# A change to a kernel

A Trainium2 kernel in Tile. Each change is traced through the code before it is run; then its result is given, and at the end why.

## The inputs

From the reference program:

~~~python
D_MODEL = 1024
BATCH = 1
SEQ = 1024
DEPTH = 1
GRID_W = 64
NA_HEAD_DIM = 64
NA_WIDTH = D_MODEL // 2
NA_HEADS = NA_WIDTH // NA_HEAD_DIM
NA_KH = 8
NA_KW = 16
GLA_HEADS = 4
GLA_VAL_WIDTH = D_MODEL - NA_WIDTH
GLA_DV = GLA_VAL_WIDTH // GLA_HEADS
GLA_DK = GLA_DV // 2
GLA_KEY_WIDTH = GLA_HEADS * GLA_DK
GLA_GATE_RANK = 16
GLA_GATE_NORM = 16.0
GLA_CHUNK = 64
D_MIX = NA_WIDTH + GLA_VAL_WIDTH
D_FF = 4 * D_MODEL
IN_SPLITS = [NA_WIDTH, NA_WIDTH, NA_WIDTH,
             GLA_KEY_WIDTH, GLA_KEY_WIDTH, GLA_VAL_WIDTH, GLA_VAL_WIDTH,
             GLA_GATE_RANK, GLA_GATE_RANK]
D_IN = sum(IN_SPLITS)
EPS = 1e-6
kernel_name = "hybrid_natten_gla_encoder_block"
_drawn_inputs = setup_inputs
def setup_inputs(seed: int = 0) -> dict:
    key = jax.random.key(seed)
    ks = jax.random.split(key, 16)
    nrm = lambda k, shape, s: jax.random.normal(k, shape, jnp.float32) * s
    L = DEPTH
    return {
        "x": nrm(ks[0], (BATCH, SEQ, D_MODEL), 1.0),
        "ln_mix_g": 1.0 + nrm(ks[1], (L, D_MODEL), 0.02),
        "w_in": nrm(ks[2], (L, D_MODEL, D_IN), D_MODEL ** -0.5),
        "na_rpb": nrm(ks[3], (L, NA_HEADS, 2 * NA_KH - 1, 2 * NA_KW - 1), 0.02),
        "gla_gate_up_fwd": nrm(ks[4], (L, GLA_GATE_RANK, GLA_KEY_WIDTH), GLA_GATE_RANK ** -0.5),
        "gla_gate_bias_fwd": nrm(ks[5], (L, GLA_KEY_WIDTH), 0.1),
        "gla_gate_up_bwd": nrm(ks[6], (L, GLA_GATE_RANK, GLA_KEY_WIDTH), GLA_GATE_RANK ** -0.5),
        "gla_gate_bias_bwd": nrm(ks[7], (L, GLA_KEY_WIDTH), 0.1),
        "gla_norm_g": 1.0 + nrm(ks[8], (L, GLA_DV), 0.02),
        "w_out": nrm(ks[9], (L, D_MIX, D_MODEL), D_MIX ** -0.5),
        "ln_ff_g": 1.0 + nrm(ks[10], (L, D_MODEL), 0.02),
        "w_ff1": nrm(ks[11], (L, D_MODEL, D_FF), D_MODEL ** -0.5),
        "w_ff2": nrm(ks[12], (L, D_FF, D_MODEL), D_FF ** -0.5),
        "ln_final_g": 1.0 + nrm(ks[13], (D_MODEL,), 0.02),
    }
def setup_inputs(seed=0):
    import zlib
    import numpy as np
    out = dict(_drawn_inputs(seed))
    spreads = {}
    factors = {'ln_mix_g': 2.951,
     'na_rpb': 41.136,
     'gla_gate_bias_fwd': 4.035,
     'gla_gate_bias_bwd': 4.263,
     'gla_norm_g': 6.445,
     'ln_ff_g': 10.278,
     'ln_final_g': 7.498}
    for name, (base, spread) in spreads.items():
        noise = np.random.default_rng([zlib.crc32(name.encode()), seed]).standard_normal(out[name].shape)
        drawn = base * np.exp(spread * noise) if base else spread * noise
        out[name] = __import__('jax').numpy.asarray(drawn.astype(out[name].dtype))
    for name, factor in factors.items():
        out[name] = (out[name] * factor).astype(out[name].dtype)
    return out
~~~

## The kernel

This version passes the check below. Parts that the changes do not touch are left out, as marked.

~~~python
from contextlib import ExitStack
import numpy as np
import concourse.bass as bass
import concourse.tile as tile
from concourse import mybir
from concourse._compat import with_exitstack
from concourse.masks import make_identity
F32 = mybir.dt.float32
F32R = mybir.dt.float32r
U32 = mybir.dt.uint32
AF = mybir.ActivationFunctionType
ALU = mybir.AluOpType
PSUM = bass.MemoryType.PSUM
DRAM = bass.MemoryType.DRAM
P = 128
D = 1024
T = 1024
H = 512
NK = D // P
ROWS, COLS = 16, 64
NB = 8
CW = 8
NH = 8
GH = 4
CH = 64
NCH = T // CH
FF = 4096
FCH = 4
EPS = 1e-6
LNSH = 2.0 ** -44
NEG = -1.0e36
GLA_PRE = 11
GLA_MID = 7
GLA_LATE = 8
GLA_FILL = (
# ... lines 36 to 40 left out
FILL_ORDER = (('v', 0), ('r', 0), ('v', 1), ('q', 1), ('r', 1), ('v', 2), ('v', 3), ('r', 3), ('r', 2), ('n', 0))
SOON = 200
SOON_W = 100
SOON_O = 100
SOON_V = 50
NA_PRE = 8
NA_LATE = 4
NA_NEXT = 1
NA_FILL = (
# ... lines 50 to 54 left out
WARM = 8
@with_exitstack
def block_kernel(ctx, tc, xT, g_mix, w_in, w_z, rpb, na_mask, gu, gb, g_gla, sel_f, sel_b,
                 rst, w_out, g_ff, w1, w2, g_fin, out):
    nc = tc.nc
    V, S, DMA, G = nc.vector, nc.scalar, nc.sync, nc.gpsimd
    L = "left"
    R = "right"
    pool = lambda name, side, bufs=1: tc.tile_pool(name=name, bufs=bufs, side=side)
    ps = ctx.enter_context(tc.tile_pool(name="ps", bufs=2, space=PSUM))
    dr = ctx.enter_context(tc.tile_pool(name="dr", bufs=1, space=DRAM))
    cst = ctx.enter_context(pool("cst", L))
    ctx.enter_context(pool("padl", L)).tile([P, 16], F32, tag="padl", name="padl")
    stg = ctx.enter_context(pool("stg", L, 2))
    ctx.enter_context(pool("padr", R)).tile([P, 24], F32, tag="padr", name="padr")
    def bank(tag, name):
        return ps.tile([P, H], F32, tag=tag, name=name)
    ident = cst.tile([P, P], F32, tag="ident", name="ident")
    make_identity(nc, ident)
    ones = cst.tile([P, P], F32, tag="ones", name="ones")
    V.memset(ones, 1.0)
    gmix = cst.tile([P, NK], F32, tag="gmix", name="gmix")
    gff = cst.tile([P, NK], F32, tag="gff", name="gff")
    gfin = cst.tile([P, NK], F32, tag="gfin", name="gfin")
    ggla = cst.tile([P, 1], F32, tag="ggla", name="ggla")
    gbs = cst.tile([P, GH], F32, tag="gbs", name="gbs")
# ... lines 81 to 83 left out
    small = cst.tile([P, 8], F32, tag="small", name="small")
# ... lines 85 to 91 left out
        def matmul(self, *args, **kw):
            tc.keep_in_program_order(nc.tensor.matmul(*args, **kw))
        def transpose(self, *args, **kw):
            tc.keep_in_program_order(nc.tensor.transpose(*args, **kw))
    PE = Ordered()
    class Fill:
        def __init__(self):
            self.gens, self.lates = [], []
        def add(self, gen, name=None):
            self.gens.append((gen, name))
        def later(self, steps, do, name):
            self.lates.append([steps, do, name])
        def step(self):
            try:
                next(self.gens[0][0])
            except StopIteration:
                self.gens.pop(0)
                return 0
            for t in self.lates:
                t[0] -= 1
            while self.lates and self.lates[0][0] <= 0:
                self.lates.pop(0)[1]()
            return 1
        def run(self, steps=1 << 30):
            while steps > 0 and self.gens:
                steps -= self.step()
        def at(self, table, *place):
            for i in place:
                table = table[i]
            self.run(table)
        def until(self, name):
            while any(n == name for _, n in self.gens):
                self.step()
            while any(t[2] == name for t in self.lates):
                self.lates.pop(0)[1]()
    def weights(block, eng=None):
        with tc.high_priority(offset=SOON_W):
            wf = stg.tile([P, D], F32, tag="wf", name="wf")
            DMA.dma_start(wf, block)
            return split(wf, eng)
    def split(wf, eng=None, steps=1):
        wh = stg.tile([P, D], F32R, tag="wh", name="wh")
        wl = stg.tile([P, D], F32R, tag="wl", name="wl")
        for i in range(steps):
            c = slice(i * D // steps, (i + 1) * D // steps)
            S.copy(wh[:, c], wf[:, c])
            (eng or V).tensor_tensor(wl[:, c], wf[:, c], wh[:, c].bitcast(F32), op=ALU.subtract)
        return wh, wl
    def product(dst, w, xh, xl, ks=range(NK), woff=0, first=True, last=True):
        wh, wl = w
        for k in ks:
            a = wh[:, woff + k * P: woff + (k + 1) * P]
            b = wl[:, woff + k * P: woff + (k + 1) * P]
            h, l = xh(k), xl(k)
            PE.matmul(dst, a, h, start=first and k == ks[0], stop=False)
            PE.matmul(dst, a, l, start=False, stop=False)
            PE.matmul(dst, b, h, start=False, stop=last and k == ks[-1])
            yield
    def run(gen):
        for _ in gen:
            pass
    def rstd_from(v, scale, wk, tag, n, tmp=None, bufs=1, y=None, split=False):
        if y is None:
            y = wk.tile([P, n], F32, tag=tag + "y", name=tag + "y")
        t = wk.tile([P, n], F32, tag=tmp or tag + "t", name=tag + "t", bufs=bufs)
        S.activation(t, v, AF.Ln, bias=epsb, scale=scale * LNSH)
        S.activation(y, t, AF.Exp, bias=expb, scale=-0.5)
        u = wk.tile([P, n], F32, tag=tmp or tag + "u", name=tag + "u", bufs=bufs)
        if split:
            V.tensor_scalar(u, v, -0.5 * scale, -0.5 * EPS, op0=ALU.mult, op1=ALU.add)
        else:
            S.activation(u, v, AF.Identity, bias=epsn, scale=-0.5 * scale)
        S.activation(t, y, AF.Square)
        V.tensor_tensor(t, t, u, op=ALU.mult)
        V.scalar_tensor_tensor(y, t, 1.5, y, op0=ALU.add, op1=ALU.mult)
        return y
    yg_pool = ctx.enter_context(ExitStack())
    yg_p = yg_pool.enter_context(pool("yg", L))
    yg = [yg_p.tile([P, T], F32, tag=f"yg{h}", name=f"yg{h}") for h in range(GH)]
    n_stack = ExitStack()
    n_p = n_stack.enter_context(pool("nT", R))
    nh = n_p.tile([P, NK, T], F32R, tag="nh", name="nh")
    nl = n_p.tile([P, NK, T], F32R, tag="nl", name="nl")
    rms = n_p.tile([P, T], F32, tag="rms", name="rms")
    def proj_part(d, w, c0, n):
        c = slice(c0, c0 + n)
        return product(d[:, c0 % H:c0 % H + n], w, lambda k: nh[:, k, c], lambda k: nl[:, k, c])
    def proj(blk, evac):
        w = weights(w_in[blk], G)
        for hf in range(2):
            d = bank("mm", f"proj{blk}_{hf}")
            yield from proj_part(d, w, hf * H, H)
            evac(hf, d)
# ... lines 185 to 187 left out
    zT = g0.tile([P, T], F32R, tag="zT", name="zT")
    guh = g0.tile([P, GH * P], F32R, tag="guh", name="guh")
    gul = g0.tile([P, GH * P], F32R, tag="gul", name="gul")
    rsts = g0.tile([P, H], F32, tag="rsts", name="rsts")
    qd, kd = {}, {}
    def qk_evac(g, which):
        dic, sc, t = ((qd, 0.125, "q"), (kd, 1.0, "k"))[which]
        for i in range(2):
            dic[2 * g + i] = g0.tile([P, T], F32, tag=f"{t}d{i}", name=f"{t}d{2*g+i}")
        def ev(hf, d):
            c = slice(hf * H, (hf + 1) * H)
            for i in range(2):
                dst = dic[2 * g + i]
                a, b = (slice(0, 64), slice(64, 128))[::1 - 2 * i]
                V.scalar_tensor_tensor(dst[a, c], d[a, :], sc, rms[a, c], op0=ALU.mult, op1=ALU.mult)
                S.copy(dst[b, c], dst[a, c])
        return ev
    Q = 256
    with pool("x", R) as xp:
        xq, wf0 = [], []
        wzf = xp.tile([P, NK, 32], F32, tag="wzf", name="wzf")
        wz = xp.tile([P, NK, P], F32R, tag="wz", name="wz")
        V.memset(wz.bitcast(U32), 0)
        guf = xp.tile([P, GH * P], F32, tag="guf", name="guf")
        def load_x(q):
            xs = xp.tile([P, NK, Q], F32, tag="xs", name="xs", bufs=4)
            for k0, k1 in ((0, 2), (2, 4), (4, 6), (6, 8)) if q == 0 else ((0, 4), (4, 8)):
                DMA.dma_start(xs[:, k0:k1, :], xT[:, k0:k1, q * Q:(q + 1) * Q])
            xq.append(xs)
        def load_w(blk):
            wf = stg.tile([P, D], F32, tag="wf", name="wf")
            for c in (slice(0, D // 2), slice(D // 2, D)):
                DMA.dma_start(wf[:, c], w_in[blk, :, c])
            wf0.append(wf)
        def do_x(q):
            sl = slice(q * Q, (q + 1) * Q)
            xs = xq[q]
            for k in range(NK):
                S.activation(nh[:, k, sl], xs[:, k, :], AF.Copy, scale=gmix[:, k:k + 1])
                V.scalar_tensor_tensor(nl[:, k, sl], xs[:, k, :], gmix[:, k:k + 1],
                                       nh[:, k, sl].bitcast(F32), op0=ALU.mult, op1=ALU.subtract)
# ... lines 229 to 243 left out
        def z_mm(q):
            hf, o = divmod(q * Q, H)
            if o == 0:
                zb[hf] = bank("mm", f"z{hf}")
            for k in range(NK):
                c = slice(q * Q, (q + 1) * Q)
                PE.matmul(zb[hf][:, o:o + Q], wz[:, k, :], nh[:, k, c], start=k == 0, stop=False)
                PE.matmul(zb[hf][:, o:o + Q], wz[:, k, :], nl[:, k, c], start=False, stop=k == NK - 1)
        def z_evac(hf):
            c = slice(hf * H, (hf + 1) * H)
            zf = xp.tile([64, H], F32, tag="zf", name="zf")
            V.tensor_tensor(zf, zb[hf][0:64, :], rms[0:64, c], op=ALU.mult)
            S.copy(zT[0:64, c], zf)
            V.tensor_tensor(zT[64:128, c], zf, zT[0:64, c].bitcast(F32), op=ALU.subtract)
        def qk_mm(bb, tag, w, q):
            hf, o = divmod(q * Q, H)
            if o == 0:
                bb[hf] = bank(tag, f"{tag}b{hf}")
            run(proj_part(bb[hf], w, q * Q, Q))
        warm = bank("mm", "warm")
        for _ in range(WARM):
# ... lines 265 to 304 left out
        V.tensor_tensor(gul, guf, guh.bitcast(F32), op=ALU.subtract)
        q_ev(1, qb[1])
        k_ev(1, kb[1])
    def perm(t, hf):
        return t.rearrange("p (b r c) -> p b r c", b=NB, r=ROWS)[:, :, hf * 8:(hf + 1) * 8, :]
    def nat(d):
        return d.rearrange("p (r b c) -> p b r c", r=8, b=NB)
    def na_proj(p, nm, parts, tmp):
        def ev(hf, d):
            t = tmp()
# ... lines 315 to 327 left out
    q0 = [yn_p.tile([P, T], F32R, tag=f"yn{2 + i}", name=f"q0{i}") for i in range(2)]
    rpb1 = dr.tile([CW, NH, 3, 31, CW], F32, tag="rpb1", name="rpb1")
    rpb2 = dr.tile([P, NH, 3, P], F32, tag="rpb2", name="rpb2")
    def bias_cols(cs):
        for c in cs:
            for dl in range(3):
                o = 8 * dl + 7 - c
                DMA.dma_start(rpb1[c, :, dl, :, :], rpb[:, :, o:o + CW])
    def bias_rows(rs):
        for r in rs:
            DMA.dma_start(rpb2[r * CW:(r + 1) * CW].rearrange("c h d a -> c (h d) a"),
                          rpb1[:, :, :, 15 - r:31 - r, :].rearrange("c h d a b -> c (h d) (a b)"))
    with pool("gla", R) as gp:
# ... lines 341 to 343 left out
        def gla_v(h):
            vt = gp.tile([P, NCH // 2, P], F32, tag="vtok", name=f"vtok{h}", bufs=2)
            vtok[h] = vt
            def ev(hf, d):
                tmp = gp.tile([P, H], F32, tag="g1", name="vtmp", bufs=2)
                with tc.high_priority(offset=SOON):
                    V.tensor_tensor(tmp, d, rms[:, hf * H:(hf + 1) * H], op=ALU.mult)
                def transposes():
                    tb = bank("t", f"vt{h}_{hf}")
                    for i in range(4):
                        PE.transpose(tb[:, i * P:(i + 1) * P], tmp[:, i * P:(i + 1) * P], ident)
                    S.copy(vt[:, hf * 4:(hf + 1) * 4, :], tb.rearrange("p (a b) -> p a b", a=4))
                fill.later(GLA_LATE, transposes, ("v", h))
            yield from proj(4 + h, ev)
        def gla_r(h):
            def ev(hf, d):
                c = slice(hf * H, (hf + 1) * H)
                t = gp.tile([P, H], F32, tag="g0", name="rt", bufs=2)
                m = gp.tile([P, H], F32, tag="g1", name="rm", bufs=2)
# ... lines 363 to 376 left out
        def make_masks():
            selF = gp.tile([P, 1, P], F32, tag="selF", name="selF")
            selB = gp.tile([P, 1, P], F32, tag="selB", name="selB")
            G.dma_start(selF, sel_f)
            G.dma_start(selB, sel_b)
            asb = [gp.tile([P, 4, P], F32, tag=f"asb{i}", name=f"asb{i}") for i in range(2)]
            for a in asb:
                G.memset(a, 0.0)
            masks.extend([selF, selB, asb])
        def gla_gates(h, between=0):
            b = g0.tile([P, T], F32, tag="b", name=f"b{h}")
            for hf in range(2):
# ... lines 389 to 393 left out
                t = gp.tile([P, H], F32, tag="g0", name="lt", bufs=2)
                m = gp.tile([P, H], F32, tag="g1", name="lm", bufs=2)
# ... lines 396 to 405 left out
        def gla_keys(h, b):
            b3 = b.rearrange("p (n c) -> p n c", c=CH)
            kD = g0.tile([P, T], F32, tag="kD", name=f"kD{h}")
            dec = gp.tile([P, NCH], F32, tag="dec", name=f"dec{h}", bufs=2)
            bl = gp.tile([P, NCH], F32, tag="bl", name=f"bl{h}")
# ... lines 411 to 417 left out
            qD = gp.tile([P, T], F32, tag="qD", name=f"qD{h}", bufs=2)
            kI = gp.tile([P, T], F32, tag="kI", name=f"kI{h}", bufs=2)
# ... lines 420 to 424 left out
        def gla_ktok(h, kD):
            kt = g0.tile([P, NCH // 2, P], F32, tag="kt", name=f"kt{h}", bufs=2)
            for hf in range(2):
                tb = bank("t", f"kt{h}_{hf}")
                for i in range(4):
                    j = hf * 4 + i
                    PE.transpose(tb[:, i * P:(i + 1) * P], kD[:, j * P:(j + 1) * P], ident)
                S.copy(kt[:, hf * 4:(hf + 1) * 4, :], tb.rearrange("p (a b) -> p a b", a=4))
            st = gp.tile([P, NCH, P], F32, tag="st", name=f"st{h}")
            G.memset(st[0:64, 0, :], 0.0)
            G.memset(st[64:128, NCH - 1, :], 0.0)
            return kt, st
        def gla_contrib(h, kt, st, hf):
            cb = [bank("s", f"c{h}_{hf}_{i}") for i in range(2)]
            for i in range(8):
# ... lines 440 to 451 left out
        def gla_within(h, hf, qD, kI):
            selF, selB, asb = masks
            a = [bank("s", f"a{h}_{hf}_{i}") for i in range(2)]
            for i in range(4):
                j = hf * 4 + i
                for dr_ in range(2):
                    o = 64 * dr_
                    PE.matmul(a[dr_][:, i * P:(i + 1) * P], kI[o:o + 64, j * P:(j + 1) * P],
                              qD[o:o + 64, j * P:(j + 1) * P], start=True, stop=True)
            for sel, src in ((selF, a[0]), (selB, a[1])):
                V.copy_predicated(asb[hf], sel.bitcast(U32).to_broadcast([P, 4, P]),
                                  src.rearrange("p (a b) -> p a b", a=4))
        def gla_scan(dec, st):
            for i in range(1, NCH - 1):
                V.scalar_tensor_tensor(st[0:64, i + 1, :], st[0:64, i, :], dec[0:64, i:i + 1],
                                       st[0:64, i + 1, :], op0=ALU.mult, op1=ALU.add)
                j = NCH - 1 - i
                V.scalar_tensor_tensor(st[64:128, j - 1, :], st[64:128, j, :], dec[64:128, j:j + 1],
                                       st[64:128, j - 1, :], op0=ALU.mult, op1=ALU.add)
        def gla_intra(h, hf):
            ob = bank("o", f"o{h}_{hf}")
            for i in range(4):
                PE.matmul(ob[:, i * P:(i + 1) * P], vtok[h][:, hf * 4 + i, :], masks[2][hf][:, i, :],
                          start=i == 0, stop=False, skip_group_check=True)
            return ob
        def gla_inter(hf, ob, st, qD):
            for i in range(8):
                n = hf * 8 + i
                PE.matmul(ob[:, i * CH:(i + 1) * CH], st[:, n, :], qD[:, n * CH:(n + 1) * CH],
                          start=False, stop=i == 7, skip_group_check=True)
            sq = gp.tile([P, H], F32, tag="g0", name="osq", bufs=2)
            S.activation(sq, ob, AF.Square)
            return sq
        def gla_norm(h, hf, ob, sq):
            c = slice(hf * H, (hf + 1) * H)
            v = bank("t", f"ov{h}_{hf}")
            PE.matmul(v, ones, sq, start=True, stop=True)
            r = rstd_from(v, 1.0 / P, gp, "n", H, "g1", 2)
            if (h, hf) in gated:
                V.tensor_tensor(r, yg[h][:, c], r, op=ALU.mult)
            V.tensor_tensor(yg[h][:, c], r, ob, op=ALU.mult)
            normed.add((h, hf))
        def gla_qk(g):
            for which, blk in ((0, g), (1, 2 + g)):
                yield from proj(blk, qk_evac(g, which))
        def first_q(_):
            return na_proj(0, "q", q0, lambda: gp.tile([P, H], F32, tag="g1", name="qt", bufs=2))
        def go(n):
            fill.run(n)
# ... lines 501 to 541 left out
    yn = [yn_q.tile([P, T], F32, tag=f"yn{h}", name=f"yn{h}") for h in range(2)]
    KO = (4, 5, 6, 7, 0, 1, 2, 3)
    yhl, vhl = {}, {}
    yk = lambda k: yn[k] if k < 4 else yg[k - 4]
    half = lambda pl, name: pl.tile([P, NK, 2, H], F32R, tag="half", name=name)
    def to_parts(hf, ks, eng):
        c = slice(hf * H, (hf + 1) * H)
        t = yhl[hf]
        for k in ks:
            i = KO.index(k)
            S.copy(t[:, i, 0, :], yk(k)[:, c])
            (eng if i % 2 else V).tensor_tensor(t[:, i, 1, :], yk(k)[:, c], t[:, i, 0, :].bitcast(F32), op=ALU.subtract)
    def out_mm(o, hf, w, ks):
        t = yhl[hf]
        return product(o, w, lambda k: t[:, KO.index(k), 0, :], lambda k: t[:, KO.index(k), 1, :], ks=ks)
    def sums(hf, d, ks, eng=None, w=None, ahead=()):
        w = w or weights(w_out[d], eng)
        o = bank("mm", f"op{hf}_{d}")
        for i, _ in enumerate(out_mm(o, hf, w, ks)):
            to_parts(hf, ahead[i:i + 1], G)
            yield
        add(hf, d, o)
    def add(hf, d, o):
        c = slice(hf * H, (hf + 1) * H)
        with tc.high_priority(offset=SOON_O):
            V.tensor_tensor(hT[:, d, c], hT[:, d, c], o, op=ALU.add)
    with pool("na", L) as ap, pool("qkv", L) as qp:
        msk = ap.tile([P, 4, P], F32, tag="msk", name="msk")
        G.dma_start(msk, na_mask)
        def bias_for(p):
            bt = ap.tile([P, 2, 7, P], F32, tag="bt", name=f"bt{p}")
            DMA.dma_start(bt[:, :, 0:3, :], rpb2[:, 2 * p:2 * p + 2, :, :])
            rows = msk[:, 3:4, :].to_broadcast([P, 2, P])
            for i in range(2):
                for o, src, m in ((3, 1, rows), (5, 0, rows), (0, 0, msk[:, 0:3, :])):
                    n = 3 if o == 0 else 2
                    V.scalar_tensor_tensor(bt[:, i, o:o + n, :], bt[:, i, src:src + n, :], 8.0, m,
                                           op0=ALU.mult, op1=ALU.add)
            return bt
        def qk_tiles(p):
            f = lambda pl, tag: pl.tile([P, T], F32R, tag=tag, name=f"{tag}p{p}")
            q = q0 if p == 0 else [f(yn_p, "yn3"), f(qp, "qc")] if p == 2 else [f(qp, "qa"), f(qp, "qb")]
            return q, [f(qp, f"k{i}{p % 2}") for i in range(3)]
        def na_v(p):
            vT = []
            def transposes():
                vhl[p] = ap.tile([P, NB, 2, P], F32R, tag="vhl", name=f"vhl{p}")
# ... lines 589 to 599 left out
            def ev(hf, d):
                if not hf:
                    vT.append(qp.tile([P, T], F32, tag=f"k2{1 - p % 2}", name=f"vT{p}"))
                with tc.high_priority(offset=SOON):
                    V.tensor_tensor(perm(vT[0], hf), nat(d), nat(rms[:, hf * H:(hf + 1) * H]), op=ALU.mult)
                if hf:
                    fill.later(NA_LATE, transposes, ("v", p))
            return proj(20 + p, ev)
        def softmax(p, b, q, k, bt):
# ... lines 609 to 618 left out
            sm = ap.tile([P, 2, 3], F32, tag="sm", name="sm", bufs=4)
            xs = []
            for i in range(2):
                x = ap.tile([P, 384], F32, tag="x", name="xsc", bufs=4)
# ... lines 623 to 652 left out
        def pv(p, kt, pt, ob):
            lo, hi = min(kt + 1, 3), max(kt - 1, 4)
            todo = [(0, kt, max(kt - 1, 0), lo)] if kt <= 4 else []
            if kt == 5:
                todo += [(1, 3, 4, 4), (1, 4, 4, 5)]
            if kt >= 5:
                todo.append((1, kt, hi, min(kt + 1, NB - 1)))
            for bk, k, a, b in todo:
                for i in range(2):
                    new = (i, bk) not in ob
                    if new:
                        ob[i, bk] = bank("o", f"no{p}_{i}_{bk}")
                    for part in range(2):
                        PE.matmul(ob[i, bk][:, (a % 4) * P:(b % 4 + 1) * P], vhl[p][:, k, i, :],
                                  pt[i][part][:, k % 3, a - k + 1:b - k + 2, :],
                                  start=new and part == 0,
                                  stop=part == 1 and k == min(4 * bk + 4, NB - 1),
                                  skip_group_check=True)
            if kt in (4, NB - 1):
                for i in range(2):
                    evac_o(p, i, bk, ob[i, bk])
        def evac_o(p, i, bk, o):
            tmp = qp.tile([P, H], F32, tag="qt", name="otmp", bufs=2)[0:64, :]
            S.copy(tmp, o[64:128, :])
            dst = yn[p][i * 64:(i + 1) * 64, :].rearrange("p (r b c) -> p b r c", r=ROWS, b=NB)
            pr = lambda t: t.rearrange("p (b r c) -> p b r c", b=4, r=ROWS)
            V.tensor_tensor(dst[:, 4 * bk:4 * bk + 4], pr(o[0:64, :]), pr(tmp), op=ALU.add)
        qt = lambda: qp.tile([P, H], F32, tag="qt", name="qt", bufs=2)
# ... lines 681 to 686 left out
        for p in range(NH // 2):
            if p > 1:
                yn.append(yn_p.tile([P, T], F32, tag=f"yn{p}", name=f"yn{p}"))
# ... lines 690 to 694 left out
            pt = [[ap.tile([P, 3, 3, P], F32R, tag=f"pt{i}{j}", name=f"pt{p}{i}{j}") for j in range(2)]
                  for i in range(2)]
            ob = {}
            for b in range(NB):
# ... lines 699 to 715 left out
                if b == 2 and p + 1 == NH // 2:
                    n_stack.close()
                    hT = ctx.enter_context(pool("h", R)).tile([P, NK, T], F32, tag="hT", name="hT")
# ... lines 719 to 724 left out
            pv(p, NB - 1, pt, ob)
    a2 = ctx.enter_context(pool("a2", R))
    a3 = yg_pool.enter_context(pool("a3", L))
    yp = ctx.enter_context(pool("op", R, 2))
    n2, acc = {0: half(a2, "n2_0")}, {}
    def ff_in(hf, d):
        c = slice(hf * H, (hf + 1) * H)
        sq = yp.tile([P, H], F32, tag="sq", name="sq2")
        if d == 0:
            acc[hf] = sq = yp.tile([P, H], F32, tag="acc", name=f"acc{hf}")
        S.activation(sq, hT[:, d, c], AF.Square)
        S.activation(n2[hf][:, d, 0, :], hT[:, d, c], AF.Copy, scale=gff[:, d:d + 1])
        if d:
            (V if hf else G).tensor_tensor(acc[hf], acc[hf], sq, op=ALU.add)
        V.scalar_tensor_tensor(n2[hf][:, d, 1, :], hT[:, d, c], gff[:, d:d + 1],
                               n2[hf][:, d, 0, :].bitcast(F32), op0=ALU.mult, op1=ALU.subtract)
    def ff_rstd(hf):
        v = bank("t", f"v2_{hf}")
        PE.matmul(v, ones, acc[hf], start=True, stop=True)
        rstd_from(v, 1.0 / D, yp, "rs", H, "sq", 2, y=acc[hf])
    DMA.dma_start(hT[:, :, H:T], xT[:, :, H:T])
    yhl[1] = half(a3, "y1")
    fill.run()
    w10 = weights(w_out[0], G)
    wf = stg.tile([P, D], F32, tag="wf", name="wf")
# ... lines 750 to 755 left out
    run(sums(1, 0, KO, w=w10))
    for d in range(NK):
        o = bank(("t", "s", "o")[d % 3], f"opl_{d}")
        t = yhl[0][:, NK - 1]
        run(product(o, wk, lambda k: t[:, 0, :], lambda k: t[:, 1, :], ks=(0,), woff=d * P))
        add(0, d, o)
        ff_in(0, d)
    n2[1] = half(a1, "n2_1")
    ff_in(1, 0)
    for d in range(1, NK):
        run(sums(1, d, KO, V if d < 4 else G))
        ff_in(1, d)
        if d == 3:
            ff_rstd(0)
    yg_pool.close()
    with pool("u", L) as up:
        nchunk = FF // P // FCH
        us = {}
        def ff1_part(c, j, hf, w):
            s = slice(hf * H, (hf + 1) * H)
            uh, ul = us[c, j]
            d = bank("mm" if hf else "s", f"u{c}_{j}_{hf}")
            run(product(d, w, lambda k: n2[hf][:, k, 0, :], lambda k: n2[hf][:, k, 1, :]))
            u = up.tile([P, H], F32, tag="u", name="u", bufs=2)
            V.scalar_tensor_tensor(u, d, 0.0, acc[hf], op0=ALU.max, op1=ALU.mult)
            S.activation(u, u, AF.Square)
            S.copy(uh[:, s], u)
            V.tensor_tensor(ul[:, s], u, uh[:, s].bitcast(F32), op=ALU.subtract)
        def ff1(c):
            for j in range(0, FCH, 2):
                ws = []
                for i in (j, j + 1):
                    ws.append(weights(w1[c * FCH + i]))
                    us[c, i] = (up.tile([P, T], F32R, tag="uh", name="uh", bufs=2 * FCH),
                                up.tile([P, T], F32R, tag="ul", name="ul", bufs=2 * FCH))
                if c == j == 0:
                    ff1_part(c, 0, 0, ws[0])
                    ff1_part(c, 1, 0, ws[1])
                    ff_rstd(1)
                    ff1_part(c, 0, 1, ws[0])
                    ff1_part(c, 1, 1, ws[1])
                else:
                    for i in range(2):
                        for hf in range(2):
                            ff1_part(c, j + i, hf, ws[i])
        def ff2_part(c, s, d, w):
            n = s.stop - s.start
            o = bank("o" if d % 2 else "t", f"f2_{c}_{d}_{s.start}")
            run(product(o[:, :n], w, lambda k: us[c, k][0][:, s], lambda k: us[c, k][1][:, s],
                        ks=range(FCH), woff=(d % 2) * FCH * P))
            V.tensor_tensor(hT[:, d, s], hT[:, d, s], o[:, :n], op=ALU.add)
        def ff2(c):
            for dp in range(NK // 2):
                w = weights(w2[c * (NK // 2) + dp])
                for d in (2 * dp, 2 * dp + 1):
                    for hf in range(2):
                        ff2_part(c, slice(hf * H, (hf + 1) * H), d, w)
        ff1(0)
        for c in range(1, nchunk):
            ff1(c)
            ff2(c - 1)
        wlast = []
        for dp in range(NK // 2):
            wf = stg.tile([P, D], F32, tag="wf", name="wf")
            DMA.dma_start(wf, w2[(nchunk - 1) * (NK // 2) + dp])
            wh = up.tile([P, T], F32R, tag="uh", name="uh", bufs=2 * FCH)
            wl = up.tile([P, T], F32R, tag="ul", name="ul", bufs=2 * FCH)
            S.copy(wh, wf)
            V.tensor_tensor(wl, wf, wh.bitcast(F32), op=ALU.subtract)
            wlast.append((wh, wl))
        def finish(c0, n, acc, sq):
            c = slice(c0, c0 + n)
            v = bank("mm", f"vf_{c0}")
            PE.matmul(v[:, :n], ones, acc, start=True, stop=False)
            PE.matmul(v[:, :n], ones, sq, start=False, stop=True)
            r = rstd_from(v[:, :n], 1.0 / D, up, "f", n, "sq", 3, split=True)
            yield
            for k0, k1, eng in ((0, 2, V), (2, 4, V), (6, 8, G), (4, 5, V), (5, 6, V)):
                for k in range(k0, k1):
                    (eng if c0 != H else G).tensor_tensor(hT[:, k, c], hT[:, k, c], r, op=ALU.mult)
                tc.keep_in_program_order(DMA.dma_start(out[:, k0:k1, c], hT[:, k0:k1, c]))
                yield
        before = iter(())
        for c0, n in ((0, H), (H, Q), (H + Q, Q)):
            c = slice(c0, c0 + n)
            acc = up.tile([P, n], F32, tag="acc", name=f"facc{c0}")
            for d in range(NK):
                ff2_part(nchunk - 1, c, d, wlast[d // 2])
                if d == 0:
                    S.activation(acc, hT[:, d, c], AF.Square)
                else:
                    sq = up.tile([P, n], F32, tag="sq", name="fsq", bufs=3)
                    S.activation(sq, hT[:, d, c], AF.Square)
                    if d < NK - 1:
                        V.tensor_tensor(acc, acc, sq, op=ALU.add)
                S.activation(hT[:, d, c], hT[:, d, c], AF.Copy, scale=gfin[:, d:d + 1])
                if d > 0:
                    next(before, None)
            before = finish(c0, n, acc, sq)
        for _ in before:
            pass
def _layout(x, ln_mix_g, w_in, na_rpb, gla_gate_up_fwd, gla_gate_bias_fwd, gla_gate_up_bwd,
            gla_gate_bias_bwd, gla_norm_g, w_out, ln_ff_g, w_ff1, w_ff2, ln_final_g):
    f = np.float32
    col = lambda g: np.ascontiguousarray(np.asarray(g).reshape(NK, P).T)
    def blocks(w):
        n = w.shape[1] // P
        return np.ascontiguousarray(
            w.reshape(NK, P, n, P).transpose(2, 1, 0, 3).reshape(n, P, D))
    w = np.asarray(w_in)[0]
    order = np.concatenate([np.arange(1536, 3072), np.arange(0, 1536)])
    w2 = np.asarray(w_ff2)[0]
    nchunk = FF // P // FCH
    w2b = w2.reshape(nchunk, FCH, P, NK // 2, 2, P).transpose(0, 3, 2, 4, 1, 5)
    gu = np.zeros((P, GH, P), f)
    for o in (0, 32, 64, 96):
        gu[o:o + 16, :, 0:64] = np.asarray(gla_gate_up_fwd)[0].reshape(16, GH, 64)
        gu[o + 16:o + 32, :, 64:128] = np.asarray(gla_gate_up_bwd)[0].reshape(16, GH, 64)
    gb = np.concatenate([np.asarray(gla_gate_bias_fwd)[0].reshape(GH, 64).T,
                         np.asarray(gla_gate_bias_bwd)[0].reshape(GH, 64).T], axis=0)
    qr, qc = np.divmod(np.arange(P), CW)
    r0 = np.clip(qr - 4, 0, ROWS - 8)
    kr, kc = np.divmod(np.arange(P), CW)
    rowok = (kr[None] >= r0[:, None]) & (kr[None] < r0[:, None] + 8)
    msk = np.zeros((P, 4, P), bool)
    for dl in range(3):
        j = 8 * dl + kc[None]
        msk[:, dl] = rowok & (j >= qc[:, None]) & (j < qc[:, None] + 16)
    msk[:, 3] = rowok
    tok = np.arange(P)
    same = (tok[:, None] // CH) == (tok[None] // CH)
    selF = same & (tok[:, None] <= tok[None])
    selB = same & (tok[:, None] > tok[None])
    rst = np.ones((P, H), f)
    rst[0:64, 0::CH] = 0.0
    rst[64:128, CH - 1::CH] = 0.0
    return dict(
        xT=np.ascontiguousarray(np.asarray(x)[0].T.reshape(NK, P, T).transpose(1, 0, 2)),
        g_mix=col(ln_mix_g),
        w_in=blocks(w[:, order]),
        w_z=np.ascontiguousarray(w[:, 3072:3104].reshape(NK, P, 32).transpose(1, 0, 2)),
        rpb=np.ascontiguousarray(np.pad(np.asarray(na_rpb)[0], ((0, 0), (8, 8), (0, 0)))),
        na_mask=np.where(msk, f(0), f(NEG)).astype(f),
        gu=gu.reshape(P, GH * P),
        gb=np.ascontiguousarray(gb),
        g_gla=np.ascontiguousarray(np.asarray(gla_norm_g)[0].reshape(P, 1)),
        sel_f=selF.astype(f).reshape(P, 1, P), sel_b=selB.astype(f).reshape(P, 1, P), rst=rst,
        w_out=blocks(np.asarray(w_out)[0]),
        g_ff=col(ln_ff_g),
        w1=blocks(np.asarray(w_ff1)[0]),
        w2=np.ascontiguousarray(w2b.reshape(nchunk * NK // 2, P, D)),
        g_fin=col(ln_final_g),
    )
_ORDER = ["xT", "g_mix", "w_in", "w_z", "rpb", "na_mask", "gu", "gb", "g_gla", "sel_f", "sel_b",
          "rst", "w_out", "g_ff", "w1", "w2", "g_fin"]
def kernel(**inputs):
# ... lines 912 to 916 left out
    for name in _ORDER:
        a = host[name]
        arrays[f"in_{name}"] = a
        args.append(nc.dram_tensor(f"in_{name}", a.shape, mybir.dt.from_np(a.dtype),
                                   kind="ExternalInput").ap())
    args.append(nc.dram_tensor("out_0", (P, NK, T), F32, kind="ExternalOutput").ap())
# ... lines 923 to 928 left out
~~~

## The check

Each version is built for the chip and then run in the instruction-level simulator with its race detector on. The run must end, and the outputs must be finite and agree with the reference within bounds. A version can fail by a data race, a semaphore race, a deadlock, NaN or inf, wrong values, a read of memory that it has not written, or a refusal by the build. The simulator fills memory that was never written with NaN and refuses most reads of bytes that still belong to an earlier tile. Tile gives a tile its slot at its first write; tiles of one tag take their slots in the order in which the code first writes them, while other ready work may be reordered; a deadlock over slots is found when the kernel is built.

## Change 1, to the kernel above

~~~diff
--- before.py
+++ after.py
@@ -65,7 +65,8 @@
     dr = ctx.enter_context(tc.tile_pool(name="dr", bufs=1, space=DRAM))
     cst = ctx.enter_context(pool("cst", L))
     ctx.enter_context(pool("padl", L)).tile([P, 16], F32, tag="padl", name="padl")
-    stg = ctx.enter_context(pool("stg", L, 2))
+    stg_stack = ExitStack()
+    stg = stg_stack.enter_context(pool("stg", L, 2))
     ctx.enter_context(pool("padr", R)).tile([P, 24], F32, tag="padr", name="padr")
     def bank(tag, name):
         return ps.tile([P, H], F32, tag=tag, name=name)
@@ -725,23 +726,30 @@
             pv(p, NB - 1, pt, ob)
     a2 = ctx.enter_context(pool("a2", R))
     a3 = yg_pool.enter_context(pool("a3", L))
-    yp = ctx.enter_context(pool("op", R, 2))
-    n2, acc = {0: half(a2, "n2_0")}, {}
+    yp_stack = ExitStack()
+    yp = yp_stack.enter_context(pool("op", R, 2))
+    n0, acc = half(a2, "n0"), {}
     def ff_in(hf, d):
         c = slice(hf * H, (hf + 1) * H)
-        sq = yp.tile([P, H], F32, tag="sq", name="sq2")
         if d == 0:
             acc[hf] = sq = yp.tile([P, H], F32, tag="acc", name=f"acc{hf}")
+        else:
+            sq = yp.tile([P, H], F32, tag="sq", name="sq2")
         S.activation(sq, hT[:, d, c], AF.Square)
-        S.activation(n2[hf][:, d, 0, :], hT[:, d, c], AF.Copy, scale=gff[:, d:d + 1])
         if d:
             (V if hf else G).tensor_tensor(acc[hf], acc[hf], sq, op=ALU.add)
-        V.scalar_tensor_tensor(n2[hf][:, d, 1, :], hT[:, d, c], gff[:, d:d + 1],
-                               n2[hf][:, d, 0, :].bitcast(F32), op0=ALU.mult, op1=ALU.subtract)
-    def ff_rstd(hf):
+    def ff_sum(hf):
         v = bank("t", f"v2_{hf}")
         PE.matmul(v, ones, acc[hf], start=True, stop=True)
-        rstd_from(v, 1.0 / D, yp, "rs", H, "sq", 2, y=acc[hf])
+        return v
+    def normed_h(dst, hf, d, r):
+        V.scalar_tensor_tensor(dst, hT[:, d, hf * H:(hf + 1) * H], gff[:, d:d + 1], r,
+                               op0=ALU.mult, op1=ALU.mult)
+    def to_two(h, l, x, eng=None, kept=False):
+        c = S.copy(h, x)
+        if kept:
+            tc.keep_in_program_order(c)
+        (eng or V).tensor_tensor(l, x, h.bitcast(F32), op=ALU.subtract)
     DMA.dma_start(hT[:, :, H:T], xT[:, :, H:T])
     yhl[1] = half(a3, "y1")
     fill.run()
@@ -760,100 +768,233 @@
         run(product(o, wk, lambda k: t[:, 0, :], lambda k: t[:, 1, :], ks=(0,), woff=d * P))
         add(0, d, o)
         ff_in(0, d)
-    n2[1] = half(a1, "n2_1")
     ff_in(1, 0)
     for d in range(1, NK):
         run(sums(1, d, KO, V if d < 4 else G))
         ff_in(1, d)
-        if d == 3:
-            ff_rstd(0)
+        if d == 1:
+            r0 = rstd_from(ff_sum(0), 1.0 / D, yp, "rs", H, "sq", 2, y=acc[0])
+            for k in range(NK):
+                nf = yp.tile([P, H], F32, tag="nf", name="nf")
+                normed_h(nf, 0, k, r0)
+                to_two(n0[:, k, 0, :], n0[:, k, 1, :], nf)
     yg_pool.close()
-    with pool("u", L) as up:
-        nchunk = FF // P // FCH
-        us = {}
-        def ff1_part(c, j, hf, w):
-            s = slice(hf * H, (hf + 1) * H)
-            uh, ul = us[c, j]
-            d = bank("mm" if hf else "s", f"u{c}_{j}_{hf}")
-            run(product(d, w, lambda k: n2[hf][:, k, 0, :], lambda k: n2[hf][:, k, 1, :]))
-            u = up.tile([P, H], F32, tag="u", name="u", bufs=2)
-            V.scalar_tensor_tensor(u, d, 0.0, acc[hf], op0=ALU.max, op1=ALU.mult)
-            S.activation(u, u, AF.Square)
-            S.copy(uh[:, s], u)
-            V.tensor_tensor(ul[:, s], u, uh[:, s].bitcast(F32), op=ALU.subtract)
-        def ff1(c):
-            for j in range(0, FCH, 2):
-                ws = []
-                for i in (j, j + 1):
-                    ws.append(weights(w1[c * FCH + i]))
-                    us[c, i] = (up.tile([P, T], F32R, tag="uh", name="uh", bufs=2 * FCH),
-                                up.tile([P, T], F32R, tag="ul", name="ul", bufs=2 * FCH))
-                if c == j == 0:
-                    ff1_part(c, 0, 0, ws[0])
-                    ff1_part(c, 1, 0, ws[1])
-                    ff_rstd(1)
-                    ff1_part(c, 0, 1, ws[0])
-                    ff1_part(c, 1, 1, ws[1])
+    stg_stack.close()
+    late = lambda name: tc.tile_pool(name=name, bufs=1, side=L, reuse_waits="tile")
+    mu = ctx.enter_context(late("mu"))
+    mw = ctx.enter_context(late("mw"))
+    KW = {1: "A11", 2: "A12", 3: "S4", 4: "A22", 5: "S1", 6: "S2", 7: "S3"}
+    KB = {1: "B11", 2: "B21", 3: "B22", 4: "T4", 5: "T1", 6: "T2", 7: "T3"}
+    nchunk = FF // P // FCH
+    HP = H
+    class Quarters:
+        def __init__(self, src):
+            self.src, self.t = src, {}
+            for q in ("A11", "A21", "A12", "A22"):
+                self.load(q)
+        def load(self, q):
+            t = mw.tile([P, D], F32, tag="raw", name=q, bufs=4)
+            tc.keep_in_program_order(DMA.dma_start(t, self.src[("A11", "A12", "A21", "A22").index(q)]))
+            self.t[q] = t
+        def sums(self):
+            t = self.t
+            G.tensor_tensor(t["A11"], t["A11"], t["A21"], op=ALU.subtract)
+            t["S3"] = t["A11"]
+            t["S2"] = mw.tile([P, D], F32, tag="S2", name="S2")
+            G.tensor_tensor(t["S2"], t["A22"], t["S3"], op=ALU.subtract)
+            G.tensor_tensor(t["A21"], t["A21"], t["A22"], op=ALU.add)
+            t["S1"] = t["A21"]
+        def parts(self, key, i):
+            t = self.t
+            if key != "A11" and "S3" not in t:
+                self.sums()
+            if key == "S4" and key not in t:
+                G.tensor_tensor(t["S2"], t["A12"], t["S2"], op=ALU.subtract)
+                t["S4"] = t["S2"]
+            ph = mw.tile([P, HP], F32R, tag="ph", name="ph", bufs=3)
+            pl = mw.tile([P, HP], F32R, tag="pl", name="pl", bufs=3)
+            to_two(ph, pl, t[key][:, i * HP:(i + 1) * HP], kept=True)
+            return ph, pl
+    def ub(name):
+        return mu.tile([P, H], F32, tag="ub", name=name, bufs=9)
+    def uparts(x, eng):
+        uh = mu.tile([P, H], F32R, tag="uh", name="uh", bufs=3)
+        ul = mu.tile([P, H], F32R, tag="ul", name="ul", bufs=3)
+        to_two(uh, ul, x, eng, kept=True)
+        return uh, ul
+    npt = {"B11": (n0, 0), "B21": (n0, 4)}
+    first, last = lambda p: p in (1, 2, 5), lambda p: p in (4, 3, 2)
+    class First:
+        order = (1, 2, 6, 5, 7, 3, 4)
+        def __init__(self, c):
+            self.w, self.u, self.b = Quarters(w1[c]), {}, {}
+            self.sums = {}
+        def prep(self, p, i):
+            return self.w.parts(KW[p], i)
+        def mm(self, p, g, w):
+            if first(p):
+                self.b[p in (1, 6, 7, 4), g] = bank("mm" if p == 1 else "s", f"u{p}_{g}")
+            o = self.b[p in (1, 6, 7, 4), g]
+            t, k0 = npt[KB[p]]
+            for k in range(4):
+                for a, x in ((w[0], 0), (w[0], 1), (w[1], 0)):
+                    PE.matmul(o, a[:, k * P:(k + 1) * P], t[:, k0 + k, x, :], start=first(p) and k == x == 0 and a is w[0],
+                              stop=k == 3 and a is w[1], skip_group_check=True)
+            self.evac(p, g, o)
+        def evac(self, p, g, o):
+            u = self.u
+            if p in (1, 5, 6, 4):
+                k = {1: "B11", 5: "B22", 6: "B12", 4: "B21"}[p]
+                u[k, g] = ub(f"u{k}{g}")
+                if p == 4:
+                    S.activation(u[k, g], o, AF.Relu)
+                    S.activation(u[k, g], u[k, g], AF.Square)
                 else:
-                    for i in range(2):
-                        for hf in range(2):
-                            ff1_part(c, j + i, hf, ws[i])
-        def ff2_part(c, s, d, w):
-            n = s.stop - s.start
-            o = bank("o" if d % 2 else "t", f"f2_{c}_{d}_{s.start}")
-            run(product(o[:, :n], w, lambda k: us[c, k][0][:, s], lambda k: us[c, k][1][:, s],
-                        ks=range(FCH), woff=(d % 2) * FCH * P))
-            V.tensor_tensor(hT[:, d, s], hT[:, d, s], o[:, :n], op=ALU.add)
-        def ff2(c):
-            for dp in range(NK // 2):
-                w = weights(w2[c * (NK // 2) + dp])
-                for d in (2 * dp, 2 * dp + 1):
-                    for hf in range(2):
-                        ff2_part(c, slice(hf * H, (hf + 1) * H), d, w)
-        ff1(0)
-        for c in range(1, nchunk):
-            ff1(c)
-            ff2(c - 1)
-        wlast = []
-        for dp in range(NK // 2):
-            wf = stg.tile([P, D], F32, tag="wf", name="wf")
-            DMA.dma_start(wf, w2[(nchunk - 1) * (NK // 2) + dp])
-            wh = up.tile([P, T], F32R, tag="uh", name="uh", bufs=2 * FCH)
-            wl = up.tile([P, T], F32R, tag="ul", name="ul", bufs=2 * FCH)
-            S.copy(wh, wf)
-            V.tensor_tensor(wl, wf, wh.bitcast(F32), op=ALU.subtract)
-            wlast.append((wh, wl))
-        def finish(c0, n, acc, sq):
-            c = slice(c0, c0 + n)
-            v = bank("mm", f"vf_{c0}")
-            PE.matmul(v[:, :n], ones, acc, start=True, stop=False)
-            PE.matmul(v[:, :n], ones, sq, start=False, stop=True)
-            r = rstd_from(v[:, :n], 1.0 / D, up, "f", n, "sq", 3, split=True)
-            yield
-            for k0, k1, eng in ((0, 2, V), (2, 4, V), (6, 8, G), (4, 5, V), (5, 6, V)):
-                for k in range(k0, k1):
-                    (eng if c0 != H else G).tensor_tensor(hT[:, k, c], hT[:, k, c], r, op=ALU.mult)
-                tc.keep_in_program_order(DMA.dma_start(out[:, k0:k1, c], hT[:, k0:k1, c]))
-                yield
-        before = iter(())
-        for c0, n in ((0, H), (H, Q), (H + Q, Q)):
-            c = slice(c0, c0 + n)
-            acc = up.tile([P, n], F32, tag="acc", name=f"facc{c0}")
-            for d in range(NK):
-                ff2_part(nchunk - 1, c, d, wlast[d // 2])
-                if d == 0:
-                    S.activation(acc, hT[:, d, c], AF.Square)
-                else:
-                    sq = up.tile([P, n], F32, tag="sq", name="fsq", bufs=3)
-                    S.activation(sq, hT[:, d, c], AF.Square)
-                    if d < NK - 1:
-                        V.tensor_tensor(acc, acc, sq, op=ALU.add)
-                S.activation(hT[:, d, c], hT[:, d, c], AF.Copy, scale=gfin[:, d:d + 1])
-                if d > 0:
-                    next(before, None)
-            before = finish(c0, n, acc, sq)
-        for _ in before:
-            pass
+                    S.copy(u[k, g], o)
+            else:
+                t = u[{2: "B11", 7: "B22", 3: "B12"}[p], g]
+                V.tensor_tensor(t, t, o, op=ALU.add)
+                V.scalar_tensor_tensor(t, t, 0.0, t, op0=ALU.max, op1=ALU.mult)
+    class Second:
+        order = (1, 5, 6, 3, 7, 2, 4)
+        def __init__(self, c, u):
+            self.w, self.u, self.b, self.c = Quarters(w2[c]), u, {}, c
+        def prep(self, p, i):
+            u, key = self.u, KB[p]
+            if (key, i) not in u:
+                b11, b12, b21, b22 = (u[k, i] for k in ("B11", "B12", "B21", "B22"))
+                if key == "T1":
+                    u[key, i] = ub("T1")
+                    G.tensor_tensor(u[key, i], b12, b11, op=ALU.subtract)
+                    G.tensor_tensor(b12, b22, b12, op=ALU.subtract)
+                    u["T3", i] = b12
+                elif key == "T2":
+                    G.tensor_tensor(b11, b11, u["T3", i], op=ALU.add)
+                    u[key, i] = b11
+                elif key == "T4":
+                    G.tensor_tensor(b21, b21, u["T2", i], op=ALU.subtract)
+                    u[key, i] = b21
+            return self.w.parts(KW[p], i), uparts(u[key, i], V if i else G)
+        def mm(self, p, i, wu, s=slice(0, H)):
+            (wh, wl), (uh, ul) = wu
+            for j in range(4):
+                k = (p in (1, 6, 7, 4), j)
+                if first(p) and i == 0:
+                    self.b[k] = bank(("o", "t")[j // 2] if p == 1 else ("mm", "s")[j // 2], f"f{p}_{j}")
+                o = self.b[k]
+                for n, (a, x) in enumerate(((wh, uh), (wh, ul), (wl, uh))):
+                    PE.matmul(o[:, s], a[:, j * P:(j + 1) * P], x[:, s], start=first(p) and i == n == 0,
+                              stop=i == 1 and n == 2, skip_group_check=True)
+                if i:
+                    self.evac(p, j, o, s)
+        def evac(self, p, j, o, s):
+            for d, c0 in {1: ((j, 0),), 5: ((j + 4, H),), 6: ((j, H),), 3: ((j, H),),
+                          7: ((j + 4, H),), 2: ((j, 0),), 4: ((j + 4, 0),)}[p]:
+                c = slice(c0 + s.start, c0 + s.stop)
+                V.tensor_tensor(hT[:, d, c], hT[:, d, c], o[:, s], op=ALU.add)
+    halves = []
+    def stage(st):
+        halves.extend((st, p, i) for p in st.order for i in range(2))
+    ready, done = [], [0]
+    def prep_to(n):
+        while len(ready) < min(n, len(halves)):
+            st, p, i = halves[len(ready)]
+            ready.append(st.prep(p, i))
+    def go_on(n, ahead=2):
+        for _ in range(n):
+            k = done[0]
+            prep_to(k + 1 + ahead)
+            st, p, i = halves[k]
+            st.mm(p, i, ready[k])
+            ready[k] = None
+            done[0] += 1
+    f1 = First(0)
+    stage(f1)
+    go_on(2, 1)
+    v1 = ff_sum(1)
+    r1 = ub("r1")
+    rstd_from(v1, 1.0 / D, mu, "rs", H, "uh", 3, y=r1)
+    yp_stack.close()
+    n3 = ctx.enter_context(late("n3"))
+    nt = half(a1, "nt")
+    npt["T2"], npt["T3"] = (nt, 0), (nt, 4)
+    for key in ("T1", "B22", "T4"):
+        npt[key] = (n3.tile([P, 4, 2, H], F32R, tag=key, name=key), 0)
+    def place(key, k):
+        t, k0 = npt[key]
+        return t[:, k0 + k, 0, :], t[:, k0 + k, 1, :]
+    def temp(name):
+        return mu.tile([P, H], F32, tag="ul", name=name, bufs=3)
+    b12, b22 = {}, {}
+    for k in range(4):
+        b12[k] = ub("b12") if k < 2 else mu.tile([P, H], F32, tag="uh", name="b12", bufs=3)
+        b22[k] = ub("b22")
+        normed_h(b12[k], 1, k, r1)
+        normed_h(b22[k], 1, k + 4, r1)
+        b11, t3 = temp("b11"), temp("t3")
+        G.tensor_tensor(b11, n0[:, k, 0, :].bitcast(F32), n0[:, k, 1, :].bitcast(F32), op=ALU.add)
+        V.tensor_tensor(t3, b22[k], b12[k], op=ALU.subtract)
+        V.tensor_tensor(t3, t3, b11, op=ALU.add)
+        to_two(*place("T2", k), t3, kept=True)
+    for k in range(4):
+        b11 = temp("b11")
+        G.tensor_tensor(b11, n0[:, k, 0, :].bitcast(F32), n0[:, k, 1, :].bitcast(F32), op=ALU.add)
+        G.tensor_tensor(b11, b12[k], b11, op=ALU.subtract)
+        to_two(*place("T1", k), b11, kept=True)
+    for k in range(4):
+        G.tensor_tensor(b12[k], b22[k], b12[k], op=ALU.subtract)
+        to_two(*place("T3", k), b12[k], kept=True)
+    for k in range(4):
+        to_two(*place("B22", k), b22[k], kept=True)
+    for k in range(4):
+        b21, t2 = temp("b21"), temp("t2")
+        G.tensor_tensor(b21, n0[:, k + 4, 0, :].bitcast(F32), n0[:, k + 4, 1, :].bitcast(F32), op=ALU.add)
+        G.tensor_tensor(t2, nt[:, k, 0, :].bitcast(F32), nt[:, k, 1, :].bitcast(F32), op=ALU.add)
+        V.tensor_tensor(b21, b21, t2, op=ALU.subtract)
+        to_two(*place("T4", k), b21, kept=True)
+    for c in range(nchunk):
+        f2 = Second(c, f1.u)
+        go_on(12 if c == 0 else 14)
+        if c + 1 < nchunk:
+            stage(f2)
+            f1 = First(c + 1)
+            stage(f1)
+            go_on(14)
+    stage(f2)
+    Q = 256
+    fc = {}
+    def square(c0, n, k):
+        c = slice(c0, c0 + n)
+        new = c0 not in fc
+        sq = mu.tile([P, n], F32, tag="ub", name="fsq", bufs=9)
+        S.activation(sq, hT[:, k, c], AF.Square)
+        if new:
+            fc[c0] = sq
+        else:
+            V.tensor_tensor(fc[c0], fc[c0], sq, op=ALU.add)
+        S.activation(hT[:, k, c], hT[:, k, c], AF.Copy, scale=gfin[:, k:k + 1])
+    def finish(c0, n, engs):
+        c = slice(c0, c0 + n)
+        v = bank("s", f"vf_{c0}")
+        PE.matmul(v[:, :n], ones, fc[c0], start=True, stop=True)
+        r = rstd_from(v[:, :n], 1.0 / D, mu, "f", n, "ub", 9, split=True, y=ub("fy")[:, :n])
+        for k in range(0, NK, 2):
+            for i in (k, k + 1):
+                engs[k // 2].tensor_tensor(hT[:, i, c], hT[:, i, c], r, op=ALU.mult)
+            tc.keep_in_program_order(DMA.dma_start(out[:, k:k + 2, c], hT[:, k:k + 2, c]))
+    go_on(10)
+    for k in range(NK):
+        square(H, H, k)
+    go_on(2)
+    finish(H, H, (G, V, G, G))
+    k = done[0]
+    prep_to(k + 2)
+    for c0 in (0, Q):
+        for i in range(2):
+            f2.mm(4, i, ready[k + i], slice(c0, c0 + Q))
+        for d in range(NK):
+            square(c0, Q, d)
+        finish(c0, Q, (V, V, G, V))
 def _layout(x, ln_mix_g, w_in, na_rpb, gla_gate_up_fwd, gla_gate_bias_fwd, gla_gate_up_bwd,
             gla_gate_bias_bwd, gla_norm_g, w_out, ln_ff_g, w_ff1, w_ff2, ln_final_g):
     f = np.float32
@@ -864,9 +1005,9 @@
             w.reshape(NK, P, n, P).transpose(2, 1, 0, 3).reshape(n, P, D))
     w = np.asarray(w_in)[0]
     order = np.concatenate([np.arange(1536, 3072), np.arange(0, 1536)])
-    w2 = np.asarray(w_ff2)[0]
     nchunk = FF // P // FCH
-    w2b = w2.reshape(nchunk, FCH, P, NK // 2, 2, P).transpose(0, 3, 2, 4, 1, 5)
+    w1q = np.asarray(w_ff1)[0].reshape(2, 4, P, nchunk, 2, 2, P).transpose(3, 4, 0, 2, 5, 1, 6)
+    w2q = np.asarray(w_ff2)[0].reshape(nchunk, 2, 2, P, 2, 4, P).transpose(0, 4, 1, 3, 2, 5, 6)
     gu = np.zeros((P, GH, P), f)
     for o in (0, 32, 64, 96):
         gu[o:o + 16, :, 0:64] = np.asarray(gla_gate_up_fwd)[0].reshape(16, GH, 64)
@@ -902,8 +1043,8 @@
         sel_f=selF.astype(f).reshape(P, 1, P), sel_b=selB.astype(f).reshape(P, 1, P), rst=rst,
         w_out=blocks(np.asarray(w_out)[0]),
         g_ff=col(ln_ff_g),
-        w1=blocks(np.asarray(w_ff1)[0]),
-        w2=np.ascontiguousarray(w2b.reshape(nchunk * NK // 2, P, D)),
+        w1=np.ascontiguousarray(w1q.reshape(nchunk, 4, P, D)),
+        w2=np.ascontiguousarray(w2q.reshape(nchunk, 4, P, D)),
         g_fin=col(ln_final_g),
     )
 _ORDER = ["xT", "g_mix", "w_in", "w_z", "rpb", "na_mask", "gu", "gb", "g_gla", "sel_f", "sel_b",
~~~

### Trace

**Step 1. The hunks in order.**
- `stg` moves from `ctx` to `stg_stack`, and `op` to `yp_stack`.
- `ff_in` keeps only the squares. `ff_sum`, `normed_h` and `to_two` are new, and `n0` sits in `a2`.
- Half 0 is normalised at `d == 1` through the new tag `nf`.
- `stg_stack.close()` is added, then the left pools `mu` (ub 9, uh 3, ul 3), `mw` (raw 4, S2 1, ph 3, pl 3) and later `n3`.
- `First` and `Second` compute each chunk in seven products. PSUM tags mm, s, o and t keep two banks each.
- `nt` takes the slot of `a1`.
- The tail becomes `square`, `finish` and 256-column slices of product 4.
- The host layouts of `w1` and `w2` change to `[nchunk, 4, P, D]`.

**Step 2. Do the weights match the quarters?** `w1q` splits the input dim as (2,4,P) and the output as (8,2,2,P). The transpose gives [chunk, out half, in half, p, g, k, m]. The second index is 2·out+in, which is the order `("A11", "A12", "A21", "A22")`. Column g·512+k·128+m agrees with `i * HP` and `k * P`. `w2q` gives [chunk, out half, in half, p, g, j, m], and `mm` takes `j * P`. Both agree.

**Step 3. Are the weight sums right, although they are in place?** In `First`, preps 0 and 1 use A11 and prep 2 calls `sums`. It forms S3=A11−A21 over A11, then S2=A22−S3, then S1=A21+A22 over A21. No later product uses plain A11 or A21. S4=A12−S2 overwrites S2 at product 3, and product 6 is prepared earlier in both orders (1,2,6,5,7,3,4 and 1,5,6,3,7,2,4). Closed.

**Step 4. Does `First` return the four output quarters?** Bank True carries P1, then P1+P6, then +P7, then +A22·(B21−T2). Bank False starts afresh at 2 and at 5. B11 = copy P1, plus P2. B12 = copy(P1+P6), plus P5+P3. B22 = copy P5, plus (P1+P6+P7). B21 = the final True bank. These are the Winograd quarters; the sign of T4 is turned by `b21, b21, t2, op=ALU.subtract`. Each finished quarter then receives relu squared once, by the `max`/`mult` line or by Relu and Square.

**Step 5. Is a start flag set in an open group?** In `First`, `k == x == 0 and a is w[0]` is true for one matmul per g, for products 1, 2 and 5 only. Each g has its own bank, so no other group's bits are cleared. `Second` starts at i=n=0, once per j, each j in its own bank. On the hardware, reads between contributions are allowed: the Trainium skill's PSUM page permits a synchronised read of a partial sum. The tracked tile accesses supply that synchronisation.

**Step 6. Does `Second` add to the right columns?** C11 gets P1 and P2. C12 gets U2 and P5+P3. C22 gets P5 and U3. C21 gets the last True value. The map gives (j,0), (j,H), (j+4,H) and (j+4,0) accordingly. The activations: T1=b12−b11, then T3 over b12, then T2=b11+T3 over b11 after product 1 was prepared, then b21−T2. All are formed before use.

**Step 7. PSUM slots.** `Second` product 1 takes o,o,t,t; product 5 takes mm,mm,s,s. Product 2 takes mm and s again after product 3 was evacuated. The next `First` takes mm after product 2. `finish` takes s while o and t hold product 4. Never more than eight.

**Step 8. Can `ub` with nine slots run out?** At the start: B11 twice, r1, b12 twice, b22 four times, which is exactly nine. Product 6's evacuations come after all readers of r1, b12 and b22 in the code. In a middle chunk eight quarters live and T1 is the ninth; T1 for i=1 follows the split of T1 for i=0. The next chunk's B11 follows every prep of `Second`. At the end, after `go_on(10)`, T2 and B21 hold four slots, and `square` needs at most a kept sum and short temporaries. It fits.

**Step 9. ph, pl, uh, ul with three?** `prep_to(k + 1 + ahead)` leaves k, k+1 and k+2 live, three sets. Initially uh holds the `rstd_from` temporaries and then b12[2] and b12[3], released before any `uparts`; `temp` holds at most two ul tiles.

**Step 10. Does `raw` deadlock?** `Second(c, f1.u)` issues four loads before the code has reached the remaining reads of `First`'s raw tiles. The loads wait for slots, but those reads need no new raw slot and no later DMA; they are ready work on other engines. The kept DMA order is f1(c), f2(c), f1(c+1), the order of use. A danger would be a remaining read that needs a new raw slot or a later DMA, which no printed line shows. No cycle is established.

**Step 11. Halves count.** `go_on(2,1)` plus 12 finishes the first 14. Each later 14 ends one object. The final 10 end product 7, so columns H: are complete before `square(H, H, k)`. Two more end product 2, then slices 0 and 256 of product 4 complete columns 0:H. `finish` reads sums of unscaled squares, since Square precedes the gfin Copy.

**Step 12. Pools and space.** `yg` was opened directly after `stg` on the left. The old code closed it and went on using `a1`, so `a1` does not lie above it on the left, and `stg` is on top when closed. `op` is the last printed right pool. Bytes in the old tail: u 79872 (65536+4096+2048+6144+2048), stg 24576, op 8192, total 112640. New: mu 30720, mw 32768, n3 49152, total 112640. The other tail pools are unchanged, so the peak there is the same. Before that `op` grows by 4096 for `nf`, while h, a1, a2, op, stg, yg, a3 and 16 KiB of yn come to about 196 KiB plus constants, under 208.

**Step 13. Writers before readers.** `n0` is filled for all eight k from `hT` half 0, complete after the first output loop. `r1` comes from `acc[1]` before `yp_stack.close()`. T2, T1, T3, B22 and T4 are filled for k 0..3 before `go_on(12)`. `nt` reuses yhl[0]'s slot after its last product. Half 1 of `hT` is read into b12 and b22 before any `Second` add.

**Step 14. Operands.** GpSimd touches only SBUF. VectorE instructions take one PSUM input each. PSUM reads are fp32, and outputs are 512 columns or fewer. The split drops only low×low terms as before, and the seven-product form adds modest rounding.

**Step 15. Forecast.** No fault was met. The riskiest access is the early load into `raw`; it is closed by the first-write slot rule and by `First` needing no further raw tile. The remaining doubts are the builder's handling of kept order and of `reuse_waits="tile"`. The expectation is that the version passes.

Verdict before the run: it passes the check (chance of passing: 83 in 100).

### Result

The version passed the check. It also gave the right result on a Trainium2 chip.

## Why change 1 passed

A near version deadlocked:

~~~text
DeadlockException: Deadlock detected!
Tile A12_5377 (needed by I-5378, InstDMACopy from kernel.py::796) is waiting for a slot of tag 'raw' of pool 'mw' (bufs=5); all of that tag's slots are held by A11_5146, A11_5373, A12_5150, A21_5375, A22_5152.
Tile uh_5530 (needed by I-5532, InstTensorCopy from kernel.py::749) is waiting for a slot of tag 'uh' (without tag= or offset=, a tile's tag is its name) of pool 'mu' (bufs=3); all of that tag's slots are held by uh_5460, uh_5485, uh_5510.
If the tiles on a line above must be live at the same time, raise bufs= for their tag or give some of them another tag.
  line 1063, in kernel: with tile.TileContext(nc) as tc:
~~~

From that version to this one (the hunks that bear on the fault; 5 others are left out):

~~~diff
--- before.py
+++ after.py
@@ -792,7 +794,6 @@
                 self.load(q)
         def load(self, q):
-            t = mw.tile([P, D], F32, tag="raw", name=q, bufs=5)
-            with tc.high_priority(offset=SOON_W):
-                DMA.dma_start(t, self.src[("A11", "A12", "A21", "A22").index(q)])
+            t = mw.tile([P, D], F32, tag="raw", name=q, bufs=4)
+            tc.keep_in_program_order(DMA.dma_start(t, self.src[("A11", "A12", "A21", "A22").index(q)]))
             self.t[q] = t
         def sums(self):
@@ -800,5 +801,5 @@
             G.tensor_tensor(t["A11"], t["A11"], t["A21"], op=ALU.subtract)
             t["S3"] = t["A11"]
-            t["S2"] = mw.tile([P, D], F32, tag="raw", name="S2", bufs=5)
+            t["S2"] = mw.tile([P, D], F32, tag="S2", name="S2")
             G.tensor_tensor(t["S2"], t["A22"], t["S3"], op=ALU.subtract)
             G.tensor_tensor(t["A21"], t["A21"], t["A22"], op=ALU.add)
~~~

The weak spot is `Second(c)` and `First(c + 1)` sharing the weight tags. `f1 = First(c + 1)` writes its four quarter loads before `go_on(14)` reaches `Second(c)`'s `sums()`, which first writes `t["S2"]`.

In the near version S2 also had `tag="raw"`, `bufs=5`, so by first-write order it stood behind `First(c + 1)`'s later loads. The message fits. A11_5146, A12_5150 and A22_5152 are likely `Second(c)`'s. A11_5373 and A21_5375 belong to the next object, the latter likely in the slot left by the older A21, whose S1 sum needs no S2. A12_5377 waits for a slot. The old A11 and A22 wait for S2 to read them, A12 waits for S4, and S2 waits behind A12_5377. The `uh` line is likely a consequence: three activation splits are held by matmuls lacking S2-derived weights.

Here `t["S2"] = mw.tile([P, D], F32, tag="S2", name="S2")` takes S2 out of that queue. With `bufs=4` every raw tile is a load, and freeing the older four needs no further raw tile. The rule is the stated first-write order of a tag; the cycle is read from code and message. Whether the S2 tag alone would pass, without the kept order, was not run.

The trace in hindsight. Step 10 decided it: the older object's reads "need no new raw slot", which is what S2's own tag secures. It examined `Second(c)` behind `First(c)` but not `First(c + 1)` loaded before `Second(c)`'s `sums()`, and did not name the S2 tag, so the reason is only partly given. The recounted totals hold: 112640 bytes on both sides, nine `ub` tiles, seven products. Step 12 rests on left-out lines for the place of `a1` and part of the space sum. The pass settles, for this build, the doubts about kept order and `reuse_waits="tile"` in step 15.

To carry over. When a prefetch loads the next object's tiles into a tag, check whether the current object still has a scratch tile of that tag to write first; if it has, and the tag has too few free slots for those loads, it queues behind the prefetch that waits for the current object's release.
